# Two transformer blocks with feed-forward, attention and gated residual layers in float32

A Trainium2 kernel in Tile, and a series of changes to it. Each change is traced through the code, then its result is given.

The residual stream stays in eight SBUF tiles `h0` to `h7`, each holding 128 features by 512 tokens, and the tokens are worked in two halves `A` and `B`. The float32 operands of most products are split by the scalar engine and a second engine into a `hi` and a `lo` part, and `mm3` adds three matmuls of these parts in a PSUM bank. `enter` returns a `step` whose closures normalise one half, and `begin` interleaves these closures with the products left over in `self.rest` and with the first products of the next layer. On the first `begin`, the loads of `h` wait as closures in the list `self.early` and are issued between the loads of the lead weights. Tile pools supply the slots and banks, and Tile derives the semaphores from the order in which the code writes and reads each tile.

## The inputs

The reference program's inputs, by name, type and shape:

~~~text
x: float32 [1, 512, 1024]
mem: float32 [1, 256, 1024]
ffn1_pre_g: float32 [1, 1024]
ffn1_post_g: float32 [1, 1024]
ffn1_w1: float32 [1, 1024, 2816]
ffn1_w3: float32 [1, 1024, 2816]
ffn1_w2: float32 [1, 2816, 1024]
mix_pre_g: float32 [1, 1024]
mix_post_g: float32 [1, 1024]
w_in: float32 [1, 1024, 4808]
conv_w: float32 [1, 3, 512]
w_a_out: float32 [1, 512, 1024]
w_b_out: float32 [1, 512, 1024]
w_out: float32 [1, 1024, 1024]
mem_g: float32 [1, 1024]
xattn_pre_g: float32 [1, 1024]
xattn_post_g: float32 [1, 1024]
xattn_w_q: float32 [1, 1024, 1024]
xattn_w_kv: float32 [1, 1024, 2048]
xattn_w_o: float32 [1, 1024, 1024]
ffn2_pre_g: float32 [1, 1024]
ffn2_post_g: float32 [1, 1024]
ffn2_w1: float32 [1, 1024, 2816]
ffn2_w3: float32 [1, 1024, 2816]
ffn2_w2: float32 [1, 2816, 1024]
p_2: float32 [1, 1, 512, 256]
g_mix_2: float32 [1, 1024]
w_in_2: float32 [1, 1024, 3232]
g_qa_2: float32 [1, 256]
w_qb_2: float32 [1, 256, 768]
g_kva_2: float32 [1, 128]
w_kvb_2: float32 [1, 128, 1024]
g_qn_2: float32 [1, 64]
g_kn_2: float32 [1, 64]
w_oa_2: float32 [1, 512, 1024]
w_ob_2: float32 [1, 512, 1024]
w_o_2: float32 [1, 1024, 1024]
g_mlp_2: float32 [1, 1024]
w_up_2: float32 [1, 1024, 4096]
w_down_2: float32 [1, 4096, 1024]
g_ple_2: float32 [1, 1024]
w_ple_gate_2: float32 [1, 1024, 1024]
w_ple_2: float32 [1, 256, 1024]
g_final_2: float32 [1024]
~~~

## The kernel

This version passes the check below. Parts that the changes do not touch are left out, as marked.

~~~python
import inspect
from contextlib import ExitStack
import numpy as np
import concourse.bass as bass
import concourse.tile as tile
from concourse import mybir
from concourse.masks import make_identity
from concourse._compat import with_exitstack
F32 = mybir.dt.float32
F32R = mybir.dt.float32r
I32 = mybir.dt.int32
AF = mybir.ActivationFunctionType
OP = mybir.AluOpType
AX = mybir.AxisListType
PSUM = bass.MemoryType.PSUM
P = 128
D = 1024
KD = D // P
S = 512
NT = S // P
M = 256
FF = 2816
KF = FF // P
FF2 = 4096
KF2 = FF2 // P
H = 8
TOPK = 128
EPS = 1e-6
NEG = -3.0e38
TAKEN = -3.4e38
TAKEN_BELOW = -3.2e38
MAGIC = float(0x5F3759DF - (1 << 30) - (1 << 22))
ROOT = -0.5 / 3.375**2
GAINS = ["ffn1_pre_g", "ffn1_post_g", "mix_pre_g", "mix_post_g", "mem_g", "xattn_pre_g",
         "xattn_post_g", "ffn2_pre_g", "ffn2_post_g", "g_mix_2", "g_mlp_2", "g_ple_2", "g_final_2"]
G_COL = {n: KD * i for i, n in enumerate(GAINS)}
G_QA = KD * len(GAINS)
G_KVA = G_QA + 2
G_QN = G_KVA + 1
G_KN = G_QN + 2
G_CONV = G_KN + 2
G_ALL = G_CONV + 12
T_KK, T_QI, T_VW, T_QA, T_CONV, T_GB, T_GA = 0, 1, 5, 6, 10, 22, 30
U_QL, U_CKV, U_KPE, U_KB, U_VB, U_QB, U_GA, U_GB = 0, 2, 3, 4, 5, 6, 10, 18
A, B = slice(0, S // 2), slice(S // 2, S)
HALVES = (A, B)
ALL = slice(0, S)
AHEAD = 5
BANKS = {"mm": 2, "lg": 3, "tt": 2, "o": 1}
SLOTS = {"b": 32, "t": 8, "u": 5}
def width(tok):
    return tok.stop - tok.start
class Net:
    def __init__(self, ctx, tc, a):
        self.tc, self.nc, self.a = tc, tc.nc, a
        pool = lambda name, bufs, **k: ctx.enter_context(tc.tile_pool(name=name, bufs=bufs, **k))
        self.cp = pool("cp", 1)
        self.xp = pool("xp", 16)
        self.slots = {t: pool(t + "p", n) for t, n in SLOTS.items()}
        self.sp = pool("sp", 2)
        self.wr = pool("wr", 2)
        self.wh = pool("wh", 5)
        self.wl = pool("wl", 5)
        self.banks = {t: pool(t, n, space=PSUM) for t, n in BANKS.items()}
        self.turn = 0
        self.attending = False
        self.n = 0
        self.rest = []
# ... lines 69 to 71 left out
    def nm(self, s):
        self.n += 1
        return f"{s}{self.n}"
    def slot(self, tag, shape=(P, S), dt=F32):
        return self.slots[tag].tile(list(shape), dt, tag=tag, name=self.nm(tag), padded_shape=[P, S])
    def tmp(self, shape=(P, S), dt=F32):
        return self.slot("t", shape, dt)
    def big(self, shape=(P, S), dt=F32R):
        return self.slot("b", shape, dt)
    def xt(self, shape=(P, S), dt=F32R):
        return self.xp.tile(list(shape), dt, tag="x", name=self.nm("x"), padded_shape=[P, S])
    def small(self, tag, shape, bufs=2):
        return self.sp.tile(list(shape), F32, tag=tag, name=self.nm(tag), bufs=bufs)
    def bank(self, tag):
        return self.banks[tag].tile([P, S], F32, tag=tag, name=self.nm(tag))
    def pm(self):
        self.turn += 1
        tags = ("mm",) if self.attending else ("mm", "lg")
        return self.bank(tags[self.turn % len(tags)])
    def pa(self):
        return self.bank("tt")
    def load(self, src, shape):
        nc = self.nc
        n = int(np.prod(shape[1:]))
        raw, hi, lo = (
            pool.tile([P, n], dt, tag=tag, name=self.nm(tag), padded_shape=[P, 8 * P])
            for pool, dt, tag in ((self.wr, F32, "wr"), (self.wh, F32R, "wh"), (self.wl, F32R, "wl")))
        names = " ".join(f"d{i}" for i in range(len(shape) - 1))
        view = lambda t: t.rearrange(f"p ({names}) -> p {names}", **{f"d{i}": v for i, v in enumerate(shape[1:])})
        nc.sync.dma_start(view(raw), src)
        nc.scalar.copy(hi, raw)
        self.second.tensor_tensor(lo, raw, hi.bitcast(F32), op=OP.subtract)
        return view(hi), view(lo)
    def weights(self, w, n, nk, k0=0, count=1):
        if count == 1:
            hi, lo = self.load(self.a[w][n, :, k0 : k0 + nk, :], [P, nk, P])
            return [[(hi[:, k, :], lo[:, k, :]) for k in range(nk)]]
        src = self.a[w][n : n + count, :, k0 : k0 + nk, :].rearrange("n p k c -> p n k c")
        hi, lo = self.load(src, [P, count, nk, P])
        return [[(hi[:, i, k, :], lo[:, i, k, :]) for k in range(nk)] for i in range(count)]
    def lead_weights(self, w, n, nk, k0=0, tag="b"):
        nc = self.nc
        raw = self.wr.tile([P, nk, P], F32, tag="wr", name=self.nm("wr"), padded_shape=[P, 8, P])
        src = self.a[w][n, :, k0 : k0 + nk, :]
        cuts = [0, 4, nk] if len(self.early) > 1 else [0, nk]
        for c, d in zip(cuts, cuts[1:]):
            nc.sync.dma_start(raw[:, c:d], src[:, c:d])
            go = self.early.pop(0) if self.early else None
            if go is not None:
                go()
        out = []
        for k in range(0, nk, 4):
            c = min(4, nk - k)
            hi, lo = (self.slot(tag, (P, c * P), F32R).rearrange("p (k c) -> p k c", c=P) for _ in range(2))
            nc.scalar.copy(hi, raw[:, k : k + c])
            self.lead.tensor_tensor(lo, raw[:, k : k + c], hi.bitcast(F32), op=OP.subtract)
            out += [(hi[:, i, :], lo[:, i, :]) for i in range(c)]
        return out
    def mm3(self, ps, a, b, first, last):
        mm = self.nc.tensor.matmul
        mm(ps, lhsT=a[0], rhs=b[0], start=first, stop=False)
        mm(ps, lhsT=a[0], rhs=b[1], start=False, stop=False)
        mm(ps, lhsT=a[1], rhs=b[0], start=False, stop=last)
    def lin(self, wt, xs, tok=ALL, bank=None):
        out = (bank or self.pm)()[:, : width(tok)]
        for k, x in enumerate(xs):
            self.mm3(out, wt[k], (x[0][:, tok], x[1][:, tok]), k == 0, k == len(xs) - 1)
        return out
    def begin(self, jobs, step, fill=()):
        first, second = step(A), step(B)
        wts = []
        for w, n, xs, k0, _ in jobs:
            wts.append(self.lead_weights(w, n, len(xs), k0, "b" if wts else "u"))
        todo = first["post"] + first["body"] + first["norm"][:1]
        for go in self.rest:
            if todo:
                todo.pop(0)()
            go()
        self.rest = []
        for do in todo:
            do()
        todo = (second["post"][:2] + first["norm"][1:2] + second["post"][2:] + first["norm"][2:]
                + second["body"] + second["norm"])
        def advance():
            if todo:
                todo.pop(0)()
        for go in fill:
            go()
            advance()
        for _ in range(3):
            advance()
        for tok, d in zip(HALVES, (first, second)):
            waiting = []
            for (_, _, xs, _, put), wt in zip(jobs, wts):
                waiting.append((put, self.lin(wt, xs, tok)))
                advance()
                if not any(do in todo for do in d["norm"]):
                    while waiting:
                        put, ps = waiting.pop(0)
                        put(ps, tok)
            while any(do in todo for do in d["norm"]):
                advance()
            for put, ps in waiting:
                put(ps, tok)
        for do in todo:
            do()
    def stream(self, jobs, tail=0):
        mid = len(jobs) - tail
        for w, n, xs, k0, put in jobs[:mid]:
            put(self.lin(self.weights(w, n, len(xs), k0)[0], xs), ALL)
        wts = [self.weights(w, n, len(xs), k0)[0] for w, n, xs, k0, _ in jobs[mid:]]
        for (_, _, xs, _, put), wt in zip(jobs[mid:], wts):
            put(self.lin(wt, xs, A), A)
            self.rest.append(lambda xs=xs, put=put, wt=wt: put(self.lin(wt, xs, B), B))
    def split(self, src, parts, scale=None):
        nc = self.nc
        hi, lo = parts
        if scale is None:
            nc.scalar.copy(hi, src)
            nc.vector.tensor_tensor(lo, src, hi.bitcast(F32), op=OP.subtract)
        else:
            nc.scalar.activation(hi, src, AF.Copy, scale=scale)
            nc.vector.scalar_tensor_tensor(lo, src, scale, hi.bitcast(F32), op0=OP.mult, op1=OP.subtract)
        return hi, lo
    def pair(self, shape=(P, S), alloc=None):
        alloc = alloc or self.big
        return alloc(shape), alloc(shape)
    def g(self, name, k):
        if name in self.half:
            return self.halfg[:, self.half[name] + k : self.half[name] + k + 1]
        c = (G_COL[name] if isinstance(name, str) else name) + k
        return self.gains[:, c : c + 1]
    def rsqrt(self, v, tag, bufs=2):
        nc = self.nc
        shape = list(v.shape)
        y = self.small(tag, shape, bufs)
        t = self.small(tag + "t", shape)
        with self.tc.high_priority():
            nc.vector.tensor_scalar(y.bitcast(I32), v.bitcast(I32), -0.5, MAGIC, op0=OP.mult, op1=OP.add)
            nc.vector.tensor_tensor(t, y, y, op=OP.mult)
            nc.vector.tensor_tensor(t, t, v, op=OP.mult)
# ... lines 213 to 218 left out
    def sumsq(self, srcs, tag="sh"):
        nc = self.nc
        n = srcs[0].shape[-1]
        sq = []
        for x in srcs:
            t = self.tmp((P, n)) if n > S // 2 else self.sp.tile([P, n], F32, tag=tag, name=self.nm(tag), bufs=4)
            nc.scalar.activation(t, x, AF.Square)
            sq.append(t)
        sums = [sq[:4], sq[4:-1], sq[-1:]] if len(sq) == KD else [[t] for t in sq]
        for eng, ts in zip((nc.gpsimd, nc.vector, None), sums):
            for t in ts[1:]:
                eng.tensor_tensor(ts[0], ts[0], t, op=OP.add)
        return [ts[0] for ts in sums]
    def rstd(self, accs, size, tag="r", bufs=4):
        nc = self.nc
        t = accs[0].shape[-1] // P
        ps = self.pa()
        for i in range(t):
            for j, acc in enumerate(accs):
                nc.tensor.matmul(ps[:, i : i + 1], lhsT=acc[:, i * P : (i + 1) * P], rhs=self.ones,
                                 start=j == 0, stop=j == len(accs) - 1)
        v = self.small("v", [P, t])
        nc.vector.tensor_scalar(v, ps[:, :t], ROOT / size, ROOT * EPS, op0=OP.mult, op1=OP.add)
        return self.rsqrt(v, tag, bufs)
    def rows(self, r, out):
        nc = self.nc
        t = r.shape[-1]
        ps = self.pa()
        for i in range(t):
            nc.tensor.transpose(ps[:, i * P : (i + 1) * P], r[:, i : i + 1].to_broadcast([P, P]), self.ident)
        nc.scalar.copy(out, ps[:, : t * P])
        return out
    def rowtile(self, shape=(P, S)):
        return self.sp.tile(list(shape), F32, tag="rows", name=self.nm("rows"), bufs=3, padded_shape=[P, S])
    def enter(self, gain, more=None):
        nc, h, due = self.nc, self.h, self.due
        self.due = None
        xs = [self.pair(alloc=self.xt) for _ in range(KD)]
        r = self.rowtile()
        def step(tok):
            at = {}
            def squares_f():
                at["f"] = self.sumsq([t[:, tok] for t in due[0]], "sf")
            def rstd_f():
                at["f"] = self.rstd(at["f"], D)
            def rows_f():
                at["f"] = self.rows(at["f"], self.rowtile((P, width(tok))))
            def body():
                for k in range(KD):
                    if due is not None:
                        f = due[0][k][:, tok]
                        eng = nc.vector if k in (0, 3, 6) else nc.gpsimd
                        eng.tensor_tensor(f, f, at["f"], op=OP.mult)
                        nc.vector.scalar_tensor_tensor(
                            h[k][:, tok], f, self.g(due[1], k), h[k][:, tok], op0=OP.mult, op1=OP.add)
                    if gain is not None:
                        self.split(h[k][:, tok], [t[:, tok] for t in xs[k]], self.g(gain, k))
            def squares():
                at["h"] = self.sumsq([t[:, tok] for t in h], "sh")
            def rstd():
                at["h"] = self.rstd(at["h"], D)
            def rows():
                self.rows(at["h"], r[:, tok])
                if more is not None:
                    more(tok, r, at["h"])
            return {"post": [squares_f, rstd_f, rows_f] if due is not None else [], "body": [body],
                    "norm": [squares, rstd, rows] if gain is not None else []}
        return xs, r, step
    def leave(self, f, gain):
        self.due = f, gain
    def setup(self):
        nc, a = self.nc, self.a
        c = lambda name, shape, dt=F32: self.cp.tile(shape, dt, tag=name, name=name)
        self.h = [c(f"h{k}", [P, S]) for k in range(KD)]
        self.gains = c("gains", [P, G_ALL])
        self.ones = c("ones", [P, 1])
        nc.vector.memset(self.ones, 1.0)
        nc.scalar.activation(self.small("warm", [P, 1], 1), self.ones, AF.Silu)
        nc.sync.dma_start(self.gains, a["gains"])
        def some(tok, ks):
            for k in ks:
                nc.sync.dma_start(self.h[k][:, tok], a["x"][k][:, tok])
        self.early = [lambda: some(A, range(4)), lambda: some(A, range(4, KD)), None, None, lambda: some(B, range(KD))]
        self.ident = c("ident", [P, P])
        make_identity(nc, self.ident)
        self.halves = c("halves", [P, 2])
        nc.gpsimd.dma_start(self.halves, a["halves"])
        self.halfg = c("half", [P, 2 * KD])
        self.half = {}
        for j, n in enumerate(("ffn1_post_g", "ffn2_post_g")):
            g = self.gains[:, G_COL[n] : G_COL[n] + KD]
            nc.vector.tensor_scalar(self.halfg[:, j * KD : (j + 1) * KD], g, 0.5, None, op0=OP.mult)
            self.half[n] = j * KD
    def table(self, name, alloc=None):
        t = (alloc or self.big)((P, S), F32)
        self.nc.scalar.dma_start(t, self.a[name])
        return t
    def down(self, w, f, k0, xs, add, tail=0):
        nc = self.nc
        def put(n):
            def go(ps, tok):
                if add:
                    nc.vector.tensor_tensor(f[n][:, tok], f[n][:, tok], ps, op=OP.add)
                else:
                    nc.scalar.copy(f[n][:, tok], ps)
            return go
        self.stream([(w, n, xs, k0, put(n)) for n in range(KD)], tail=tail)
    def ffn(self, pre, post, w1, w3, w2):
        nc = self.nc
        xs, r, step = self.enter(pre)
        f = [self.big(dt=F32) for _ in range(KD)]
        def up(n):
            t1, t3, u = self.tmp(), self.tmp(), self.pair()
            def first(ps, tok):
                nc.vector.tensor_tensor(t1[:, tok], ps, r[:, tok], op=OP.mult)
                nc.scalar.activation(t1[:, tok], t1[:, tok], AF.Silu)
            def second(ps, tok):
                nc.vector.tensor_tensor(t3[:, tok], ps, r[:, tok], op=OP.mult)
                nc.gpsimd.tensor_tensor(t3[:, tok], t3[:, tok], t1[:, tok], op=OP.mult)
                self.split(t3[:, tok], [t[:, tok] for t in u])
            return u, [(w1, n, xs, 0, first), (w3, n, xs, 0, second)]
        c = 0
        for size in (6, 8, 8):
            us, jobs = [], []
            for n in range(c, c + size):
                u, j = up(n)
                us.append(u)
                jobs += j
            if c == 0:
                self.begin(jobs[:AHEAD], step)
                jobs = jobs[AHEAD:]
            self.stream(jobs)
            self.down(w2, f, c, us, c > 0, tail=AHEAD if c + size == KF else 0)
            c += size
        self.leave(f, post)
    def rotated(self, w, n, xs, cos, sin, g=None, squares=None):
        nc = self.nc
        x, y = self.tmp(), self.tmp()
        def put(ps, tok):
            if squares is not None:
                nc.scalar.activation(squares[:, tok], ps, AF.Square)
            for b in range(4):
                src = slice(32 * (b ^ 1), 32 * (b ^ 1) + 32)
                nc.scalar.activation(y[32 * b : 32 * b + 32, tok], ps[src], AF.Copy, scale=1.0 if g is None else g[src])
            if g is None:
                nc.vector.tensor_tensor(x[:, tok], ps, cos[:, tok], op=OP.mult)
            else:
                nc.vector.scalar_tensor_tensor(x[:, tok], ps, g, cos[:, tok], op0=OP.mult, op1=OP.mult)
            nc.gpsimd.tensor_tensor(y[:, tok], y[:, tok], sin[:, tok], op=OP.mult)
            nc.vector.tensor_tensor(x[:, tok], x[:, tok], y[:, tok], op=OP.add)
        return x, (w, n, xs, 0, put)
    def heads(self, x):
        nc = self.nc
        out = []
        for e in range(2):
            own, other = slice(64 * e, 64 * e + 64), slice(64 - 64 * e, 128 - 64 * e)
            t = self.big()
            nc.scalar.copy(t[own], x[own])
            nc.vector.tensor_tensor(t[other], x[own], t[own].bitcast(F32), op=OP.subtract)
            out.append(t)
        return out
    def keys(self, x, e):
        nc = self.nc
        own, other = slice(64 * e, 64 * e + 64), slice(64 - 64 * e, 128 - 64 * e)
        hh, ll = self.big(), self.big()
        nc.scalar.copy(hh[own], x[own])
        nc.scalar.copy(hh[other], x[own])
        for o in (own, other):
            nc.vector.tensor_tensor(ll[o], x[own], hh[own].bitcast(F32), op=OP.subtract)
        return hh, ll
    def logits(self, ps, q, e, i, keys, n):
        mm = self.nc.tensor.matmul
        own = slice(64 * e, 64 * e + 64)
        qs = slice(i * P, i * P + P)
        hh, ll = keys
        mm(ps[:, :n], lhsT=q[:, qs], rhs=hh[:, :n], start=True, stop=False)
        mm(ps[:, :n], lhsT=q[own, qs], rhs=ll[own, :n], start=False, stop=True)
    def softmax(self, ps, scale, n, bias=None):
        nc = self.nc
        p = self.tmp((P, n))
# ... lines 399 to 412 left out
        return p
    def scale(self, out, src, z):
        self.nc.vector.tensor_scalar(out, src, z, None, op0=OP.mult)
    def turned(self, ps_, j):
        nc = self.nc
        ps = self.pa()
        n = P * len(ps_)
        for b, p in enumerate(ps_):
            nc.tensor.transpose(ps[:, b * P : b * P + P], p[:, j * P : j * P + P], self.ident)
        hi, lo = self.slot("u", (P, n), F32R), self.slot("u", (P, n), F32R)
        nc.scalar.copy(hi, ps[:, :n])
        nc.vector.tensor_tensor(lo, ps[:, :n], hi.bitcast(F32), op=OP.subtract)
        return hi, lo
# ... lines 426 to 451 left out
    def overlapped(self, units):
        last = None
        for u, work in units:
            next(u)
            for go in work:
                go()
            if last is not None:
                for _ in last:
                    pass
            last = u
        for _ in last:
            pass
    def values(self, ps, n):
        nc = self.nc
        v = self.sp.tile([P, P], F32R, tag="v64", name=self.nm("v64"), bufs=8)
        nc.scalar.copy(v[:, 0:64], ps)
        nc.vector.tensor_tensor(v[:, 64:128], ps, v[:, 0:64].bitcast(F32), op=OP.subtract)
        return v
    def projection(self, w, n, xs, r, alloc=None, light=False):
        nc = self.nc
        t = (alloc or self.tmp)((P, S), F32)
        def put(ps, tok):
            if light:
                nc.scalar.copy(t[:, tok], ps)
                if r is not None:
                    nc.gpsimd.tensor_tensor(t[:, tok], t[:, tok], r[:, tok], op=OP.mult)
            else:
                nc.vector.tensor_tensor(t[:, tok], ps, r[:, tok], op=OP.mult)
        return t, (w, n, xs, 0, put)
    def project(self, *args, **kw):
        t, job = self.projection(*args, **kw)
        self.stream([job])
        return t
    def mix(self):
        nc, h = self.nc, self.h
        cos, sin, cm = self.table("cos1"), self.table("sin1"), self.table("causal")
        def more(tok, r, rs):
            for t in (cos, sin):
                nc.gpsimd.tensor_tensor(t[:, tok], t[:, tok], r[:, tok], op=OP.mult)
# ... lines 491 to 509 left out
        first = self.cp.tile([P, P], F32, tag="first", name="first")
# ... lines 511 to 560 left out
        def units():
            for i in range(NT):
                for g in range(2):
                    yield self.group(i, g, qa, ka, v, ot, (i + 1) * P,
                                     lambda l, hd: self.softmax(l, 0.125, (i + 1) * P, bias[i])), [lambda: next(more_b, None)]
# ... lines 566 to 577 left out
    def gates(self, w, n, xs, r, count):
        tiles = []
        def steps():
            late = []
            def tanh():
                t = late.pop(0)
                self.nc.scalar.activation(t, t, AF.Tanh, scale=0.5)
            for i in range(count):
                t, job = self.projection(w, n + i, xs, r, self.big, True)
                tiles.append(t)
                self.stream([job])
                late.append(t)
                if len(late) > 1:
                    tanh()
                yield
            while late:
                tanh()
                yield
        return tiles, steps()
    def branch(self, gates, w, xs, done=None):
        for n in range(KD):
            if n % 2 == 0:
                ws = self.weights(w, n, 4, 0, 2)
            self.nc.vector.scalar_tensor_tensor(gates[n], gates[n], 1.0, self.lin(ws[n % 2], xs), op0=OP.add, op1=OP.mult)
            if done is not None:
                done(n)
    def merge(self, ga, gb, w, xb):
        merged = []
        def done(n):
            self.nc.vector.tensor_tensor(ga[n], ga[n], gb[n], op=OP.add)
            merged.append(self.split(ga[n], self.pair(alloc=self.xt), 0.5))
        self.branch(gb, w, xb, done)
        return merged
# ... lines 611 to 626 left out
        def key(n):
            self.split(self.lin(self.weights("xattn_w_k", n, KD)[0], xs, slice(0, M)), (keys[n][:, 0], keys[n][:, 1]))
        def value(c):
            ps = [self.pm() for _ in range(2)]
            for k in range(0, KD, 2):
                hi, lo = self.load(a["xattn_w_v"][c, :, k : k + 2, :], [P, 2, S])
                for kk in range(2):
                    for j in range(2):
                        x = tuple(part[:, j * P : j * P + P] for part in xs[k + kk])
                        self.mm3(ps[j], x, (hi[:, kk, :], lo[:, kk, :]), k + kk == 0, k + kk == KD - 1)
            for j in range(2):
                self.split(ps[j], vals[c, j])
        work = [lambda n=n: key(n) for n in range(KD)] + [lambda c=c: value(c) for c in range(2)]
        return [(t[:, 0], t[:, 1]) for t in keys], vals, work
    def cross(self):
# ... lines 642 to 644 left out
        self.begin([], step, work)
        self.attending = True
        os_ = []
        def head(hd):
            q = [self.split(self.project("xattn_w_q", 2 * hd + d, xs, r), self.pair()) for d in range(2)]
            ps = []
            for i in range(NT):
                l = self.bank("lg")
                for d in range(2):
                    qq = tuple(part[:, i * P : i * P + P] for part in q[d])
                    self.mm3(l[:, :M], qq, keys[2 * hd + d], d == 0, d == 1)
                ps.append(self.softmax(l, 0.0625, M))
            yield
            pt = [self.turned(ps, j) for j in range(2)]
            for d in range(2):
                o = self.bank("o" if d else "lg")
                c = (hd % 2) * M + d * P
                for j in range(2):
                    vv = tuple(part[:, c : c + P] for part in vals[hd // 2, j])
                    self.mm3(o, vv, pt[j], j == 0, j == 1)
                os_.append(self.split(o, self.pair()))
        self.overlapped((head(hd), ()) for hd in range(4))
        self.attending = False
        f = [self.big(dt=F32) for _ in range(KD)]
        self.down("xattn_w_o", f, 0, os_, False, tail=AHEAD)
        self.leave(f, "xattn_post_g")
    def mix2(self):
        nc, h, a = self.nc, self.h, self.a
        rc, rs_ = (self.table(n) for n in ("cos3", "sin3"))
        rt = self.small("rtok", [P, NT], 1)
        def more(tok, r, rs):
            i = tok.start // P
            nc.vector.tensor_copy(rt[:, i : i + NT // 2], rs)
        xs, r, step = self.enter("g_mix_2", more)
        w = "w_in_2"
        projs = [self.projection(w, n, xs, r) for n in (U_QL, U_QL + 1, U_CKV, U_KPE)]
        ql, (ck, kp) = [p[0] for p in projs[:2]], [p[0] for p in projs[2:]]
        vb, job = self.projection(w, U_VB, xs, r, self.big)
        self.begin([p[1] for p in projs] + [job], step)
        self.attending = True
        ga, more_a = self.gates(w, U_GA, xs, r, KD)
        gb, more_b = self.gates(w, U_GB, xs, r, KD)
        sca = self.small("sca", [P, NT], 1)
        sk = self.sumsq([ck])
        sk = self.sumsq([ck])
        qs = [self.split(ql[k], self.pair(), self.g(G_QA, k)) for k in range(2)]
        rk = self.rstd(sk, P)
        next(more_a)
        rk = self.rows(rk, self.rowtile())
        nc.vector.tensor_tensor(ck, ck, rk, op=OP.mult)
        cs = self.split(ck, self.pair(), self.g(G_KVA, 0))
        rq = self.rstd(self.sumsq(ql), 2 * P)
        nc.vector.tensor_scalar(sca, rq, float(np.float32(96 ** -0.5)), None, op0=OP.mult)
        next(more_a)
        t = self.tmp()
        nc.vector.tensor_tensor(t[64:96], kp[96:128], rs_[96:128], op=OP.mult)
        nc.vector.tensor_tensor(kp[64:96], kp[64:96], rc[64:96], op=OP.mult)
        nc.vector.tensor_tensor(kp[64:96], kp[64:96], t[64:96], op=OP.add)
        kt = []
        for j in range(2):
            hi, lo = self.pair()
            nc.scalar.copy(hi[64:96], kp[64:96])
            nc.vector.tensor_tensor(lo[64:96], kp[64:96], hi[64:96].bitcast(F32), op=OP.subtract)
            kt.append((hi, lo))
        wkv = self.load(a["w_kv_2"], [P, 2, S])
        def first_values(c):
            out = []
            for j in range(NT):
                ps = (self.bank("lg") if c == 0 else self.pm())[:, :256]
                cols = slice(256 * c, 256 * c + 256)
                self.mm3(ps, tuple(part[:, j * P : j * P + P] for part in cs),
                         (wkv[0][:, 1, cols], wkv[1][:, 1, cols]), True, True)
                t = self.big().rearrange("p (h d) -> p h d", d=P)
                pv = ps.rearrange("p (h d) -> p h d", d=64)
                nc.scalar.copy(t[:, :, 0:64], pv)
                nc.vector.tensor_tensor(t[:, :, 64:128], pv, t[:, :, 0:64].bitcast(F32), op=OP.subtract)
                out.append(t)
            return out
        oa = [self.big(dt=F32) for _ in range(4)]
        wq = self.weights("w_qn_2", 0, 2, 0, 4)
        state = {}
        def prepare(hd):
            bank = None if hd else lambda: self.bank("lg")
            if hd % 4 == 0:
                state["v"] = first_values(hd // 4)
                wr = self.weights("w_qr_2", hd // 2, 2, 0, 2)
                x, y = self.tmp(), self.tmp()
                nc.vector.tensor_tensor(x, self.lin(wr[0], qs, bank=bank), rc, op=OP.mult)
                nc.vector.tensor_tensor(y, self.lin(wr[1], qs, bank=bank), rs_, op=OP.mult)
                nc.vector.tensor_tensor(x, x, y, op=OP.add)
                state["r"] = self.split(x, self.pair())
            k = self.lin([[part[:, 0, 64 * hd : 64 * hd + P] for part in wkv]], [cs], bank=bank)
            q = self.lin(wq[hd // 2], qs, bank=bank)
            out = []
            for e in range(2):
                own = slice(64 * e, 64 * e + 64)
                turn = slice(32 * ((hd + e) % 4), 32 * ((hd + e) % 4) + 32)
                parts = []
                for src, dst in ((k, kt[e]), (q, self.pair((96, S)))):
                    hi, lo = dst
                    nc.scalar.copy(hi[0:64], src[own])
                    nc.vector.tensor_tensor(lo[0:64], src[own], hi[0:64].bitcast(F32), op=OP.subtract)
                    parts.append((hi[0:96], lo[0:96]))
                nc.scalar.copy(hi[64:96], state["r"][0][turn].bitcast(F32))
                nc.vector.tensor_copy(lo[64:96], state["r"][1][turn].bitcast(F32))
                out.append((parts[1], parts[0], state["v"]))
            return out
        r2 = self.small("rsq", [P, NT], 1)
        nc.vector.scalar_tensor_tensor(r2, rt, 1.0 / 64, rt, op0=OP.mult, op1=OP.mult)
        wide = lambda t: t.unsqueeze(2).to_broadcast([P, NT, 2])
        two = lambda t: t.rearrange("p (t e) -> p t e", e=2)
        def head_factors(sq):
            ps = self.pm()
            for i in range(NT):
                nc.tensor.matmul(ps[:, 2 * i : 2 * i + 2], lhsT=sq[:, i * P : i * P + P], rhs=self.halves, start=True, stop=True)
            v = self.small("v2", [P, 2 * NT])
            nc.vector.tensor_tensor(two(v), two(ps[:, : 2 * NT]), wide(r2), op=OP.mult)
            nc.vector.tensor_scalar(v, v, ROOT, ROOT * EPS, op0=OP.mult, op1=OP.add)
            y = self.rsqrt(v, "rh", 6)
            nc.vector.tensor_tensor(two(y), two(y), wide(rt), op=OP.mult)
            return y
# ... lines 766 to 780 left out
        def second_values():
            for j in range(NT):
                ps = self.pm()
                nc.tensor.transpose(ps[:, :P], vb[:, j * P : j * P + P], self.ident)
                for e in range(2):
                    vbs[e].append(self.values(ps[:, 64 * e : 64 * e + 64], j))
        qb, scb = [], []
        def queries(t):
            sq = self.tmp()
            x, job = self.rotated(w, U_QB + t, xs, *rot, self.g(G_QN, 0), sq)
            self.stream([job])
            sc = self.small("scb", [P, 2 * NT], 4)
            nc.vector.tensor_scalar(sc, head_factors(sq), 0.125, None, op0=OP.mult)
            scb.append(sc)
            qb.extend(self.heads(x))
# ... lines 796 to 800 left out
        for _ in range(3):
            next(more_a)
        def head(hd, q, keys, va):
            ps = []
            for i in range(NT):
                l = self.bank("lg")
                tok = slice(i * P, i * P + P)
                self.mm3(l, (q[0][:, tok], q[1][:, tok]), keys, True, True)
                ps.append(self.softmax(l, sca[:, i : i + 1], S))
            yield
            o, low = self.pv(ps, [va[j][:, hd % 4, :] for j in range(NT)])
            own = slice(64 * (hd % 2), 64 * (hd % 2) + 64)
            nc.vector.tensor_tensor(oa[hd // 2][own], o[0:64], low, op=OP.add)
        ob = []
        def units():
# ... lines 816 to 822 left out
            for g in range(2):
                for i in range(NT):
                    yield self.group(i, g, qb, kbs[g], vbs[g], ob, S,
                                     lambda l, hd: self.softmax(l, scb[hd // 2][:, 2 * i + hd % 2 : 2 * i + hd % 2 + 1], S)), work.pop(0)
        self.overlapped(units())
        for _ in more_b:
            pass
        self.attending = False
        xa = [self.split(t, self.pair(alloc=self.xt)) for t in oa]
        self.branch(ga, "w_oa_2", xa)
        merged = self.merge(ga, gb, "w_ob_2", [self.split(t, self.pair()) for t in ob])
        self.down("w_o_2", h, 0, merged, True, tail=AHEAD)
    def mlp(self):
        nc, h = self.nc, self.h
        xs, r, step = self.enter("g_mlp_2")
        def up(n):
            t, u = self.tmp(), self.pair()
            def put(ps, tok):
                nc.vector.tensor_tensor(t[:, tok], ps, r[:, tok], op=OP.mult)
                nc.vector.scalar_tensor_tensor(t[:, tok], t[:, tok], 0.0, t[:, tok], op0=OP.max, op1=OP.mult)
                self.split(t[:, tok], [p[:, tok] for p in u])
            return u, ("w_up_2", n, xs, 0, put)
        for c in range(0, KF2, 8):
            us = [up(n) for n in range(c, c + 8)]
            jobs = [j for _, j in us]
            if c == 0:
                self.begin(jobs[:AHEAD], step)
                jobs = jobs[AHEAD:]
            self.stream(jobs)
            if c + 8 == KF2:
                self.ple_parts()
            self.down("w_down_2", h, c, [u for u, _ in us], True, tail=AHEAD if c + 8 == KF2 else 0)
    def ple_parts(self):
        self.ps_ = []
        for k in range(2):
            t = self.tmp()
            self.nc.scalar.dma_start(t, self.a["p_2"][k])
            self.ps_.append(self.split(t, self.pair()))
    def ple(self):
        nc, h = self.nc, self.h
        xs, r, step = self.enter("g_ple_2")
        pl = [self.big(dt=F32) for _ in range(KD)]
        def given(n):
            for i, wt in enumerate(self.weights("w_ple_2", n, 2, 0, 4)):
                nc.scalar.copy(pl[n + i], self.lin(wt, self.ps_))
        def job(n):
            t = self.tmp()
            def put(ps, tok):
                nc.vector.tensor_tensor(t[:, tok], ps, r[:, tok], op=OP.mult)
                nc.scalar.activation(t[:, tok], t[:, tok], AF.Sigmoid)
                nc.vector.tensor_tensor(t[:, tok], t[:, tok], pl[n][:, tok], op=OP.mult)
                nc.vector.tensor_tensor(h[n][:, tok], h[n][:, tok], t[:, tok], op=OP.add)
            return ("w_ple_gate_2", n, xs, 0, put)
        jobs = [job(n) for n in range(KD)]
        self.begin(jobs[:4], step, [lambda n=n: given(n) for n in (0, 4)])
        self.stream(jobs[4:], tail=4)
    def final(self):
        nc, h = self.nc, self.h
        def step(tok):
            at = {}
            def squares():
                at["r"] = self.sumsq([t[:, tok] for t in h])
            def rstd():
                at["r"] = self.rstd(at["r"], D)
            def rows():
                n = width(tok)
                outs = [self.tmp((P, 2 * n)).rearrange("p (k t) -> p k t", k=2) for _ in range(KD // 2)]
                shared = {3: None, 5: None, 7: None}
                for k in shared:
                    shared[k] = outs[k // 2][:, k % 2]
                    nc.scalar.activation(shared[k], h[k][:, tok], AF.Copy, scale=self.g("g_final_2", k))
                r = self.rows(at["r"], self.rowtile((P, n)))
                for k in range(KD):
                    t = outs[k // 2]
                    if k in shared:
                        nc.gpsimd.tensor_tensor(t[:, k % 2], t[:, k % 2], r, op=OP.mult)
                    else:
                        nc.vector.scalar_tensor_tensor(
                            t[:, k % 2], h[k][:, tok], self.g("g_final_2", k), r, op0=OP.mult, op1=OP.mult)
                    if k % 2:
                        nc.sync.dma_start(self.a["out"][k - 1 : k + 1, :, tok].rearrange("k p t -> p k t"), t)
            return {"post": [squares, rstd, rows], "body": [], "norm": []}
        self.begin([], step)
@with_exitstack
def net_kernel(ctx: ExitStack, tc: tile.TileContext, a, upto=99):
    net = Net(ctx, tc, a)
    net.setup()
    steps = [
        lambda: net.ffn("ffn1_pre_g", "ffn1_post_g", "ffn1_w1", "ffn1_w3", "ffn1_w2"),
        net.mix,
        net.cross,
        lambda: net.ffn("ffn2_pre_g", "ffn2_post_g", "ffn2_w1", "ffn2_w3", "ffn2_w2"),
        net.mix2,
        net.mlp,
# ... lines 917 to 919 left out
    for s in steps[:upto]:
        s()
    if upto < len(steps):
        step = net.enter(None)[2]
        net.begin([], step)
        for k in range(KD):
            tc.nc.sync.dma_start(a["out"][k], net.h[k])
def _tiles(w, cols=None):
    w = np.asarray(w)
    if cols is not None:
        w = w[:, cols]
    k, n = w.shape
    return np.ascontiguousarray(w.reshape(k // P, P, n // P, P).transpose(2, 1, 0, 3))
def _feature_major(x):
    x = np.asarray(x)
    t, d = x.shape
    return np.ascontiguousarray(x.T.reshape(d // P, P, t))
def _columns_1():
    r = np.arange
    q_a, k_a, v_a, q_i, k_i, w_i = r(0, 512), r(512, 576), r(576, 640), r(640, 1152), r(1152, 1216), r(1216, 1224)
    gate_b, gate_c, conv_in = r(1224, 1736), r(1736, 2248), r(2248, 2760)
    g_a, g_b = r(2760, 3784), r(3784, 4808)
    cols = [k_a, k_i, q_i, v_a, w_i, v_a[:56], q_a]
    for j in range(4):
        s = slice(j * P, j * P + P)
        cols += [gate_c[s], conv_in[s], gate_b[s]]
    return np.concatenate(cols + [g_b, g_a])
_HALVES_64 = np.concatenate([np.arange(0, 16), np.arange(32, 48), np.arange(16, 32), np.arange(48, 64)])
_SWAP_32 = np.concatenate([np.arange(16, 32), np.arange(0, 16)])
def _columns_2():
    r = np.arange
    k_pe = r(384, 416)
    heads = lambda start, n: np.concatenate([start + 64 * i + _HALVES_64 for i in range(n)])
    return np.concatenate([r(0, 256), r(256, 384), k_pe, k_pe[_SWAP_32], k_pe, k_pe[_SWAP_32],
                           heads(928, 2), r(1056, 1184), heads(416, 8), r(1184, 3232)])
def _columns_qb():
    plain = [96 * h + np.arange(64) for h in range(H)]
    turned = []
    for c in (0, 4):
        rope = [96 * h + 64 + np.arange(32) for h in range(c, c + 4)]
        turned += rope + [r[_SWAP_32] for r in rope]
    return np.concatenate(plain), np.concatenate(turned)
def _angles(pos, dim):
    e = -np.arange(0, dim, 2, dtype=np.float32) / np.float32(dim)
    inv = (10000.0 ** e.astype(np.float64)).astype(np.float32)
    return pos.astype(np.float32)[:, None] * inv[None, :]
def _tables():
# ... lines 967 to 969 left out
    out["cos1"] = np.tile(np.cos(a), (4, 1))
    out["sin1"] = np.tile(np.concatenate([np.sin(a), -np.sin(a)]), (2, 1))
    b = np.concatenate([_angles(t // 64, 32).T, _angles(t % 64, 32).T])
    out["cos2"] = np.tile(np.cos(b), (4, 1))
    out["sin2"] = np.tile(np.concatenate([np.sin(b), -np.sin(b)]), (2, 1))
# ... lines 975 to 977 left out
    out["cos3"] = np.tile(np.cos(c), (8, 1))
    out["sin3"] = np.tile(np.concatenate([-np.sin(c), np.sin(c)]), (4, 1))
# ... lines 980 to 986 left out
def _arrays(i):
# ... lines 988 to 994 left out
    for n in ("g_qn_2", "g_kn_2"):
        g = i[n][0][_HALVES_64]
        swapped = np.concatenate([g[32:], g[:32]])
        cols += [np.tile(g, 2)[:, None], np.tile(swapped, 2)[:, None]]
# ... lines 999 to 1015 left out
def kernel(**inputs):
# ... lines 1017 to 1020 left out
    a = {n: nc.dram_tensor(f"in_{n}", v.shape, mybir.dt.from_np(v.dtype), kind="ExternalInput").ap()
         for n, v in arrays.items()}
    a["out"] = nc.dram_tensor("out_0", (KD, P, S), F32, kind="ExternalOutput").ap()
# ... lines 1024 to 1029 left out
~~~

## The check

Each version is built for the chip and then run in the instruction-level simulator with its race detector on. The run must end, and the outputs must be finite and agree with the reference within bounds. A version can fail by a data race (a PSUM bank conflict among them), a semaphore race, a deadlock, NaN or inf, wrong values, a read of memory that it has not written, or a refusal by the build. The simulator fills memory that was never written with NaN and refuses most reads of bytes that still belong to an earlier tile. Tile gives a tile its slot at its first write; tiles of one tag take their slots in the order in which the code first writes them, while other ready work may be reordered; a deadlock over slots is found when the kernel is built.

## Change 1, to the kernel above

~~~diff
--- before.py
+++ after.py
@@ -112,13 +112,7 @@
     def lead_weights(self, w, n, nk, k0=0, tag="b"):
         nc = self.nc
         raw = self.wr.tile([P, nk, P], F32, tag="wr", name=self.nm("wr"), padded_shape=[P, 8, P])
-        src = self.a[w][n, :, k0 : k0 + nk, :]
-        cuts = [0, 4, nk] if len(self.early) > 1 else [0, nk]
-        for c, d in zip(cuts, cuts[1:]):
-            nc.sync.dma_start(raw[:, c:d], src[:, c:d])
-            go = self.early.pop(0) if self.early else None
-            if go is not None:
-                go()
+        nc.sync.dma_start(raw, self.a[w][n, :, k0 : k0 + nk, :])
         out = []
         for k in range(0, nk, 4):
             c = min(4, nk - k)
@@ -132,8 +126,8 @@
         mm(ps, lhsT=a[0], rhs=b[0], start=first, stop=False)
         mm(ps, lhsT=a[0], rhs=b[1], start=False, stop=False)
         mm(ps, lhsT=a[1], rhs=b[0], start=False, stop=last)
-    def lin(self, wt, xs, tok=ALL, bank=None):
-        out = (bank or self.pm)()[:, : width(tok)]
+    def lin(self, wt, xs, tok=ALL):
+        out = self.pm()[:, : width(tok)]
         for k, x in enumerate(xs):
             self.mm3(out, wt[k], (x[0][:, tok], x[1][:, tok]), k == 0, k == len(xs) - 1)
         return out
@@ -142,6 +136,9 @@
         wts = []
         for w, n, xs, k0, _ in jobs:
             wts.append(self.lead_weights(w, n, len(xs), k0, "b" if wts else "u"))
+            go = self.early.pop(0) if self.early else None
+            if go is not None:
+                go()
         todo = first["post"] + first["body"] + first["norm"][:1]
         for go in self.rest:
             if todo:
@@ -291,18 +288,18 @@
         c = lambda name, shape, dt=F32: self.cp.tile(shape, dt, tag=name, name=name)
         self.h = [c(f"h{k}", [P, S]) for k in range(KD)]
         self.gains = c("gains", [P, G_ALL])
-        self.ones = c("ones", [P, 1])
-        nc.vector.memset(self.ones, 1.0)
-        nc.scalar.activation(self.small("warm", [P, 1], 1), self.ones, AF.Silu)
-        nc.sync.dma_start(self.gains, a["gains"])
+        nc.scalar.dma_start(self.gains, a["gains"])
         def some(tok, ks):
             for k in ks:
                 nc.sync.dma_start(self.h[k][:, tok], a["x"][k][:, tok])
-        self.early = [lambda: some(A, range(4)), lambda: some(A, range(4, KD)), None, None, lambda: some(B, range(KD))]
+        some(A, range(3))
+        self.early = [lambda: some(A, range(3, KD)), None, lambda: some(B, range(KD))]
         self.ident = c("ident", [P, P])
         make_identity(nc, self.ident)
+        self.ones = c("ones", [P, 1])
+        nc.vector.memset(self.ones, 1.0)
         self.halves = c("halves", [P, 2])
-        nc.gpsimd.dma_start(self.halves, a["halves"])
+        nc.scalar.dma_start(self.halves, a["halves"])
         self.halfg = c("half", [P, 2 * KD])
         self.half = {}
         for j, n in enumerate(("ffn1_post_g", "ffn2_post_g")):
@@ -710,7 +707,7 @@
         def first_values(c):
             out = []
             for j in range(NT):
-                ps = (self.bank("lg") if c == 0 else self.pm())[:, :256]
+                ps = self.pm()[:, :256]
                 cols = slice(256 * c, 256 * c + 256)
                 self.mm3(ps, tuple(part[:, j * P : j * P + P] for part in cs),
                          (wkv[0][:, 1, cols], wkv[1][:, 1, cols]), True, True)
@@ -724,17 +721,16 @@
         wq = self.weights("w_qn_2", 0, 2, 0, 4)
         state = {}
         def prepare(hd):
-            bank = None if hd else lambda: self.bank("lg")
             if hd % 4 == 0:
                 state["v"] = first_values(hd // 4)
                 wr = self.weights("w_qr_2", hd // 2, 2, 0, 2)
                 x, y = self.tmp(), self.tmp()
-                nc.vector.tensor_tensor(x, self.lin(wr[0], qs, bank=bank), rc, op=OP.mult)
-                nc.vector.tensor_tensor(y, self.lin(wr[1], qs, bank=bank), rs_, op=OP.mult)
+                nc.vector.tensor_tensor(x, self.lin(wr[0], qs), rc, op=OP.mult)
+                nc.vector.tensor_tensor(y, self.lin(wr[1], qs), rs_, op=OP.mult)
                 nc.vector.tensor_tensor(x, x, y, op=OP.add)
                 state["r"] = self.split(x, self.pair())
-            k = self.lin([[part[:, 0, 64 * hd : 64 * hd + P] for part in wkv]], [cs], bank=bank)
-            q = self.lin(wq[hd // 2], qs, bank=bank)
+            k = self.lin([[part[:, 0, 64 * hd : 64 * hd + P] for part in wkv]], [cs])
+            q = self.lin(wq[hd // 2], qs)
             out = []
             for e in range(2):
                 own = slice(64 * e, 64 * e + 64)
~~~

The change loads each lead weight in one DMA, runs `self.early` from `begin`, rearranges the loads and constants in `setup`, and drops the `bank` argument so those products use `pm`. Two things are to be checked: whether every part of `h` is loaded before `step` reads it, and whether the two `mm` banks suffice for `first_values` and `prepare` while `attending` is set.

`setup` itself issues `some(A, range(3))` and puts three entries in `self.early`: columns `A` of `h3` to `h7`, `None`, and columns `B` of all eight tiles. The first `begin` comes from `ffn` with `jobs[:AHEAD]`, five jobs, and its loop pops one entry after each `lead_weights`. Passes one to three empty the list. `step(A)` and `step(B)` only build closures, and the closures that read `h` are called from `todo`, below that loop. All sixteen half tiles are therefore written ahead of their first reader, and Tile makes each reader wait for its DMA.

With `attending` set, `pm` offers the tag `mm` alone, two banks. In `first_values` each `ps` is read by one copy and one subtraction before the next `pm()`. In `prepare` each `wr` product is read by its own multiply. Only `k` and `q` are held together, which makes two banks, and the loop `for e in range(2)` reads both before another `pm()`. `prepare` is a plain function, so no other caller takes a bank in between, and the readers write SBUF without needing a bank. Each bank comes free.

Verdict: it passes the check.

Result: the version passed the check.

## Change 2, to the kernel above

~~~diff
--- before.py
+++ after.py
@@ -112,13 +112,7 @@
     def lead_weights(self, w, n, nk, k0=0, tag="b"):
         nc = self.nc
         raw = self.wr.tile([P, nk, P], F32, tag="wr", name=self.nm("wr"), padded_shape=[P, 8, P])
-        src = self.a[w][n, :, k0 : k0 + nk, :]
-        cuts = [0, 4, nk] if len(self.early) > 1 else [0, nk]
-        for c, d in zip(cuts, cuts[1:]):
-            nc.sync.dma_start(raw[:, c:d], src[:, c:d])
-            go = self.early.pop(0) if self.early else None
-            if go is not None:
-                go()
+        nc.sync.dma_start(raw, self.a[w][n, :, k0 : k0 + nk, :])
         out = []
         for k in range(0, nk, 4):
             c = min(4, nk - k)
~~~

The change replaces the loop in `lead_weights`, which split the weight load and popped `self.early`, with a single DMA into `raw`. Two things are to be checked: whether the single DMA fills every block of `raw` that the `hi` and `lo` instructions read, and whether every entry of `self.early` that loads `h` is run before the first `step` reads `h`.

The new line `nc.sync.dma_start(raw, self.a[w][n, :, k0 : k0 + nk, :])` writes a tile of shape `[P, nk, P]` from a source of the same shape. The loop below reads `raw[:, k : k + c]` for `k` = 0 and 4 when `nk` is 8, so every block that `hi` and `lo` use has been filled.

`setup` loads no part of `h` directly. It stores the loads as closures in `self.early`: entry 0 loads `A` of `h0` to `h3`, entry 1 loads `A` of `h4` to `h7`, and entry 4 loads `B` of all eight. The only `self.early.pop(0)` in the kernel stood in the removed loop. `begin` calls `lead_weights` five times, and all five entries remain in the list, uncalled.

`begin` then runs `first["body"]`. At `k` = 0 it calls `self.split(h[k][:, tok], ...)`, whose `nc.scalar.activation(hi, src, AF.Copy, scale=scale)` reads `h0`. No DMA and no engine has written `h0` by then, so the read meets memory that was never filled.

Verdict: it reads memory that it has not written, or goes out of bounds.

Result: the version read memory that it had not written, or went out of bounds.

~~~text
RuntimeError: Attempt to read data for sbuf tensor h0_94 (id: 6) accessed memory that's uninitialized
~~~

## Change 3, on top of change 1

~~~diff
--- before.py
+++ after.py
@@ -866,7 +866,7 @@
             def put(ps, tok):
                 nc.vector.tensor_tensor(t[:, tok], ps, r[:, tok], op=OP.mult)
                 nc.scalar.activation(t[:, tok], t[:, tok], AF.Sigmoid)
-                nc.vector.tensor_tensor(t[:, tok], t[:, tok], pl[n][:, tok], op=OP.mult)
+                nc.gpsimd.tensor_tensor(t[:, tok], t[:, tok], pl[n][:, tok], op=OP.mult)
                 nc.vector.tensor_tensor(h[n][:, tok], h[n][:, tok], t[:, tok], op=OP.add)
             return ("w_ple_gate_2", n, xs, 0, put)
         jobs = [job(n) for n in range(KD)]
@@ -881,22 +881,11 @@
             def rstd():
                 at["r"] = self.rstd(at["r"], D)
             def rows():
-                n = width(tok)
-                outs = [self.tmp((P, 2 * n)).rearrange("p (k t) -> p k t", k=2) for _ in range(KD // 2)]
-                shared = {3: None, 5: None, 7: None}
-                for k in shared:
-                    shared[k] = outs[k // 2][:, k % 2]
-                    nc.scalar.activation(shared[k], h[k][:, tok], AF.Copy, scale=self.g("g_final_2", k))
-                r = self.rows(at["r"], self.rowtile((P, n)))
+                r = self.rows(at["r"], self.rowtile((P, width(tok))))
                 for k in range(KD):
-                    t = outs[k // 2]
-                    if k in shared:
-                        nc.gpsimd.tensor_tensor(t[:, k % 2], t[:, k % 2], r, op=OP.mult)
-                    else:
-                        nc.vector.scalar_tensor_tensor(
-                            t[:, k % 2], h[k][:, tok], self.g("g_final_2", k), r, op0=OP.mult, op1=OP.mult)
-                    if k % 2:
-                        nc.sync.dma_start(self.a["out"][k - 1 : k + 1, :, tok].rearrange("k p t -> p k t"), t)
+                    t = self.tmp((P, width(tok)))
+                    nc.vector.scalar_tensor_tensor(t, h[k][:, tok], self.g("g_final_2", k), r, op0=OP.mult, op1=OP.mult)
+                    nc.sync.dma_start(self.a["out"][k][:, tok], t)
             return {"post": [squares, rstd, rows], "body": [], "norm": []}
         self.begin([], step)
 @with_exitstack
~~~

The change moves one multiply in `ple` to `nc.gpsimd` and rewrites the output loop of `final` with one tile, one vector instruction and one DMA per `k`. Two things are to be checked: whether every operand of the moved multiply lies in SBUF, and whether each `t` in `rows` keeps its `t` slot until its DMA to `out` has read it.

In `put` of `ple`, `t` is `self.tmp()`, from the pool of tag `t`, and `pl[n]` is `self.big(dt=F32)`, from the pool of tag `b`. Both pools are made without `space=PSUM`, so they lie in SBUF. The PSUM operand `ps` is read by the first vector multiply only. The Trainium skill's page "PSUM — Partial Sum Buffer" bars GpSimd from PSUM, and the moved multiply has no operand there. It follows the Sigmoid on `t` and precedes the vector add into `h[n]`; Tile puts a semaphore on both edges. `given(0)` and `given(4)` fill `pl[0]` to `pl[7]` as `fill` of `begin`, before any `put` of `ple`.

In `rows` each `t` has one writer, the vector instruction, and one reader, the DMA to `out[k][:, tok]`. Tile releases a slot after all accessors of its tile, so a later tile of tag `t` waits for that DMA to complete. Two halves make sixteen tiles over eight slots, of which at most four still hold a `t` of `ple` for the entries in `self.rest`; those entries read no output tile. Each DMA needs only its own tile, so every slot returns. Eight values of `k` and two halves cover `out`, each with `h` times gain times `r`.

Verdict: it passes the check.

Result: the version passed the check.

## Change 4, to the kernel above

~~~diff
--- before.py
+++ after.py
@@ -870,7 +870,7 @@
             def put(ps, tok):
                 nc.vector.tensor_tensor(t[:, tok], ps, r[:, tok], op=OP.mult)
                 nc.scalar.activation(t[:, tok], t[:, tok], AF.Sigmoid)
-                nc.vector.tensor_tensor(t[:, tok], t[:, tok], pl[n][:, tok], op=OP.mult)
+                nc.gpsimd.tensor_tensor(t[:, tok], t[:, tok], pl[n][:, tok], op=OP.mult)
                 nc.vector.tensor_tensor(h[n][:, tok], h[n][:, tok], t[:, tok], op=OP.add)
             return ("w_ple_gate_2", n, xs, 0, put)
         jobs = [job(n) for n in range(KD)]
@@ -885,22 +885,11 @@
             def rstd():
                 at["r"] = self.rstd(at["r"], D)
             def rows():
-                n = width(tok)
-                outs = [self.tmp((P, 2 * n)).rearrange("p (k t) -> p k t", k=2) for _ in range(KD // 2)]
-                shared = {3: None, 5: None, 7: None}
-                for k in shared:
-                    shared[k] = outs[k // 2][:, k % 2]
-                    nc.scalar.activation(shared[k], h[k][:, tok], AF.Copy, scale=self.g("g_final_2", k))
-                r = self.rows(at["r"], self.rowtile((P, n)))
+                r = self.rows(at["r"], self.rowtile((P, width(tok))))
                 for k in range(KD):
-                    t = outs[k // 2]
-                    if k in shared:
-                        nc.gpsimd.tensor_tensor(t[:, k % 2], t[:, k % 2], r, op=OP.mult)
-                    else:
-                        nc.vector.scalar_tensor_tensor(
-                            t[:, k % 2], h[k][:, tok], self.g("g_final_2", k), r, op0=OP.mult, op1=OP.mult)
-                    if k % 2:
-                        nc.sync.dma_start(self.a["out"][k - 1 : k + 1, :, tok].rearrange("k p t -> p k t"), t)
+                    t = self.tmp((P, width(tok)))
+                    nc.vector.scalar_tensor_tensor(t, h[k][:, tok], self.g("g_final_2", k), r, op0=OP.mult, op1=OP.mult)
+                    nc.sync.dma_start(self.a["out"][k][:, tok], t)
             return {"post": [squares, rstd, rows], "body": [], "norm": []}
         self.begin([], step)
 @with_exitstack
~~~

The change has `nc.gpsimd` do the multiply by `pl[n]` in `ple`, and makes `final` compute and store each `k` separately instead of in pairs. Two things are to be checked: whether the eight `t` slots can serve the sixteen output tiles of both halves in order, and whether `t` and `pl[n]` are both in memory that `nc.gpsimd` can reach.

`SLOTS` gives tag `t` eight slots, and `rows` of `final` now writes eight tiles per half, each `[P, 256]` within the padded `[P, S]`. `sumsq` takes no `t` slot here, because its `n` is 256 and the test is `n > S // 2`. `rowtile` draws from `sp`. An output tile is written by one vector instruction and read by one DMA, and that DMA needs no other tile. `stream(jobs[4:], tail=4)` in `ple` leaves at most four entries in `self.rest` holding a `t` tile each. At least four slots thus circulate among the sixteen output tiles, and each comes back when its own DMA has completed. The entries in `self.rest` read no output tile, so no circle forms.

For the multiply, `t` comes from the pool `tp` and `pl[n]` from the pool `bp`, both SBUF by default. The Trainium skill's page "PSUM — Partial Sum Buffer" says GpSimd cannot touch PSUM; `ps` is consumed by the vector instruction two lines earlier. Sigmoid, multiply and the add into `h[n]` all use `t`, so Tile orders the three engines.

Verdict: it passes the check.

Result: the version passed the check.

## Change 5, to the kernel above

~~~diff
--- before.py
+++ after.py
@@ -142,6 +142,9 @@
         wts = []
         for w, n, xs, k0, _ in jobs:
             wts.append(self.lead_weights(w, n, len(xs), k0, "b" if wts else "u"))
+            go = self.early.pop(0) if self.early else None
+            if go is not None:
+                go()
         todo = first["post"] + first["body"] + first["norm"][:1]
         for go in self.rest:
             if todo:
~~~

The change adds to the job loop of `begin` a pop and call of the next `self.early` entry, beside the pops already in `lead_weights`. Two things are to be checked: whether every load of `h` in `self.early` is still issued before `step` reads that half, and whether `cuts`, chosen from `len(self.early)`, still covers all `nk` blocks of `raw`.

`self.early` starts with five entries: `A` of `h0` to `h3`, `A` of `h4` to `h7`, `None`, `None`, and `B` of all eight. In the first `begin`, job 0 finds a length of 5, so `lead_weights` issues two DMAs and pops entries 0 and 1. The added lines then pop entry 2, a `None`. Job 1 finds a length of 2 and pops entries 3 and 4, and entry 4 issues the `B` loads. The list is now empty, and the added `pop` is guarded by `if self.early`. The closures of `step` that read `h` run from `todo`, which is built after all five jobs. Both halves of all eight tiles have been loaded in code order before any of them.

`cuts` is computed once per call, before its loop pops anything. Lengths 5 and 2 give `[0, 4, nk]`; for jobs 2, 3 and 4 the length is 0, which gives `[0, nk]`. With `nk` = 8 the first covers blocks 0 to 3 and 4 to 7, and the second covers 0 to 7. Every block read by `hi` and `lo` has been written in each case.

Verdict: it passes the check.

Result: the version passed the check.

## Change 6, to the kernel above

~~~diff
--- before.py
+++ after.py
@@ -46,6 +46,8 @@
 HALVES = (A, B)
 ALL = slice(0, S)
 AHEAD = 5
+LEAD = "ubwww"
+LATE = {"tail": 8, "spare": 3}
 BANKS = {"mm": 2, "lg": 3, "tt": 2, "o": 1}
 SLOTS = {"b": 32, "t": 8, "u": 5}
 def width(tok):
@@ -119,10 +121,11 @@
             go = self.early.pop(0) if self.early else None
             if go is not None:
                 go()
+        make = self.xt if tag == "x" else lambda shape: self.slot(tag, shape, F32R)
         out = []
         for k in range(0, nk, 4):
             c = min(4, nk - k)
-            hi, lo = (self.slot(tag, (P, c * P), F32R).rearrange("p (k c) -> p k c", c=P) for _ in range(2))
+            hi, lo = (make((P, c * P)).rearrange("p (k c) -> p k c", c=P) for _ in range(2))
             nc.scalar.copy(hi, raw[:, k : k + c])
             self.lead.tensor_tensor(lo, raw[:, k : k + c], hi.bitcast(F32), op=OP.subtract)
             out += [(hi[:, i, :], lo[:, i, :]) for i in range(c)]
@@ -140,8 +143,8 @@
     def begin(self, jobs, step, fill=()):
         first, second = step(A), step(B)
         wts = []
-        for w, n, xs, k0, _ in jobs:
-            wts.append(self.lead_weights(w, n, len(xs), k0, "b" if wts else "u"))
+        for (w, n, xs, k0, _), tag in zip(jobs, LEAD):
+            wts.append(self.lead_weights(w, n, len(xs), k0, tag) if tag != "w" else self.weights(w, n, len(xs), k0)[0])
         todo = first["post"] + first["body"] + first["norm"][:1]
         for go in self.rest:
             if todo:
@@ -175,11 +178,12 @@
                 put(ps, tok)
         for do in todo:
             do()
-    def stream(self, jobs, tail=0):
+    def stream(self, jobs, tail=0, spare=0):
         mid = len(jobs) - tail
         for w, n, xs, k0, put in jobs[:mid]:
             put(self.lin(self.weights(w, n, len(xs), k0)[0], xs), ALL)
-        wts = [self.weights(w, n, len(xs), k0)[0] for w, n, xs, k0, _ in jobs[mid:]]
+        wts = [self.lead_weights(w, n, len(xs), k0, "x") if i < spare else self.weights(w, n, len(xs), k0)[0]
+               for i, (w, n, xs, k0, _) in enumerate(jobs[mid:])]
         for (_, _, xs, _, put), wt in zip(jobs[mid:], wts):
             put(self.lin(wt, xs, A), A)
             self.rest.append(lambda xs=xs, put=put, wt=wt: put(self.lin(wt, xs, B), B))
@@ -313,7 +317,7 @@
         t = (alloc or self.big)((P, S), F32)
         self.nc.scalar.dma_start(t, self.a[name])
         return t
-    def down(self, w, f, k0, xs, add, tail=0):
+    def down(self, w, f, k0, xs, add, tail=0, spare=0):
         nc = self.nc
         def put(n):
             def go(ps, tok):
@@ -322,7 +326,7 @@
                 else:
                     nc.scalar.copy(f[n][:, tok], ps)
             return go
-        self.stream([(w, n, xs, k0, put(n)) for n in range(KD)], tail=tail)
+        self.stream([(w, n, xs, k0, put(n)) for n in range(KD)], tail=tail, spare=spare)
     def ffn(self, pre, post, w1, w3, w2):
         nc = self.nc
         xs, r, step = self.enter(pre)
@@ -348,7 +352,7 @@
                 self.begin(jobs[:AHEAD], step)
                 jobs = jobs[AHEAD:]
             self.stream(jobs)
-            self.down(w2, f, c, us, c > 0, tail=AHEAD if c + size == KF else 0)
+            self.down(w2, f, c, us, c > 0, **(LATE if c + size == KF else {}))
             c += size
         self.leave(f, post)
     def rotated(self, w, n, xs, cos, sin, g=None, squares=None):
@@ -666,7 +670,7 @@
         self.overlapped((head(hd), ()) for hd in range(4))
         self.attending = False
         f = [self.big(dt=F32) for _ in range(KD)]
-        self.down("xattn_w_o", f, 0, os_, False, tail=AHEAD)
+        self.down("xattn_w_o", f, 0, os_, False, **LATE)
         self.leave(f, "xattn_post_g")
     def mix2(self):
         nc, h, a = self.nc, self.h, self.a
@@ -685,7 +689,6 @@
         ga, more_a = self.gates(w, U_GA, xs, r, KD)
         gb, more_b = self.gates(w, U_GB, xs, r, KD)
         sca = self.small("sca", [P, NT], 1)
-        sk = self.sumsq([ck])
         sk = self.sumsq([ck])
         qs = [self.split(ql[k], self.pair(), self.g(G_QA, k)) for k in range(2)]
         rk = self.rstd(sk, P)
@@ -851,7 +854,7 @@
             self.stream(jobs)
             if c + 8 == KF2:
                 self.ple_parts()
-            self.down("w_down_2", h, c, [u for u, _ in us], True, tail=AHEAD if c + 8 == KF2 else 0)
+            self.down("w_down_2", h, c, [u for u, _ in us], True, **(LATE if c + 8 == KF2 else {}))
     def ple_parts(self):
         self.ps_ = []
         for k in range(2):
~~~

The change picks lead weight storage by `LEAD`, lengthens the tail of three `down` calls with some weights in `x` slots, and drops a repeated `sumsq`. Two things are to be checked: whether the `x` slots holding tail weights can be freed for the `xs` of the next `enter`, and whether the remaining `lead_weights` calls empty `self.early` before `second` reads `h`.

A tail weight with tag `"x"` and `nk` = 8 takes two pairs, four tiles, so `spare` = 3 uses 12 of the 16 slots of `xp`. Their last readers are the `B` products in `self.rest`. These read the weights and the old activations, write a bank, and use none of the new `xs`. After `ffn`, the three `post` closures are each followed by one of these products, so all three precede `body`, which first writes the new `x` tiles. Those slots come free.

In the first `begin`, `zip(jobs, LEAD)` sends job 0 (`u`) and job 1 (`b`) to `lead_weights` and jobs 2 to 4 (`w`) to `self.weights`, which does not touch `self.early`. Job 0 sees length 5 and pops both `A` loads. Job 1 sees length 3 and pops the two `None` entries. The fifth entry, `some(B, range(KD))`, stays in the list.

The next `lead_weights` call is in the tail of the last `down` of this `ffn`. Long before it, `second["body"]` runs from `todo`, and its `split` at `k` = 0 reads `h0` in columns `B`, which nothing has written.

Verdict: it reads memory that it has not written, or goes out of bounds.

Result: the version read memory that it had not written, or went out of bounds.

~~~text
RuntimeError: Attempt to read data for sbuf tensor h0_94 (id: 6) accessed memory that's uninitialized
~~~

## Change 7, on top of change 3

~~~diff
--- before.py
+++ after.py
@@ -136,9 +136,6 @@
         wts = []
         for w, n, xs, k0, _ in jobs:
             wts.append(self.lead_weights(w, n, len(xs), k0, "b" if wts else "u"))
-            go = self.early.pop(0) if self.early else None
-            if go is not None:
-                go()
         todo = first["post"] + first["body"] + first["norm"][:1]
         for go in self.rest:
             if todo:
~~~

The change removes from the job loop of `begin` the lines that pop and call the next entry of `self.early`. Two things are to be checked: whether the loads of `h` listed in `self.early` are issued before `first` and `second` read those columns, and whether `lead_weights` fills `raw` for each job independently of those entries.

In the version it starts from, `setup` issues `some(A, range(3))` at once, which loads columns `A` of `h0`, `h1` and `h2`. The rest is held in `self.early`: `A` of `h3` to `h7`, `None`, and `B` of all eight. In that version `lead_weights` contains no `pop`, so the removed lines of `begin` were the only place that called these entries. After the change `self.early` keeps its three entries for good.

`lead_weights` fills `raw` with the single DMA `nc.sync.dma_start(raw, self.a[w][n, :, k0 : k0 + nk, :])`, all `nk` blocks, without using that list. The weights of the five lead jobs are therefore complete.

After the job loop `begin` runs `first["body"]` over columns `A`. For `k` = 0, 1 and 2 `split` reads columns that `setup` has loaded. At `k` = 3 `nc.scalar.activation(hi, src, AF.Copy, scale=scale)` reads `h3`, which no instruction has written. The `B` columns are missing from all eight tiles too, but `second["body"]` comes later, in the second `todo`, so `h3` is met first.

Verdict: it reads memory that it has not written, or goes out of bounds.

Result: the version read memory that it had not written, or went out of bounds.

~~~text
RuntimeError: Attempt to read data for sbuf tensor h3_97 (id: 9) accessed memory that's uninitialized
~~~
